# A change to a kernel

A Trainium2 kernel in Tile. Each change is traced through the code before it is run; then its result is given, and at the end why.

## The inputs

From the reference program:

~~~python
D_MODEL = 4096
BATCH = 1
SEQ = 256
DEPTH = 1
MIX_WIDTH = 2 * D_MODEL
D_SSM = MIX_WIDTH // 2
SSM_HEADDIM = 64
SSM_HEADS = D_SSM // SSM_HEADDIM
SSM_GROUPS = 8
SSM_HEADS_PER_GROUP = SSM_HEADS // SSM_GROUPS
SSM_STATE = 128
SSM_CHUNK = 128
D_XBC = D_SSM + 2 * SSM_GROUPS * SSM_STATE
D_LRU = MIX_WIDTH - D_SSM
LRU_BLOCK = 256
LRU_HEADS = D_LRU // LRU_BLOCK
LRU_C = 8.0
CONV_WIDTH = 4
NORM_EPS = 1e-5
DEEPNORM_ALPHA = (2.0 * DEPTH) ** 0.25
DEEPNORM_BETA = (8.0 * DEPTH) ** -0.25
SPLIT_SIZES = (D_SSM, D_XBC, SSM_HEADS, D_LRU, D_LRU)
SPLIT_POINTS = tuple(int(v) for v in np.cumsum(SPLIT_SIZES)[:-1])
D_IN_PROJ = sum(SPLIT_SIZES)
kernel_name = "hymba_style_ssd_rglru_deepnorm"
_first_inputs = setup_inputs
_narrow_inputs = setup_inputs
~~~

The reference program's inputs, by name, type and shape:

~~~text
x: float32 [1, 256, 4096]
w_in: float32 [1, 4096, 18496]
ssd_conv_w: float32 [1, 4, 6144]
ssd_conv_b: float32 [1, 6144]
ssd_dt_bias: float32 [1, 64]
ssd_a_log: float32 [1, 64]
ssd_d: float32 [1, 64]
ssd_norm_w: float32 [1, 4096]
lru_conv_w: float32 [1, 4, 4096]
lru_conv_b: float32 [1, 4096]
lru_wa: float32 [1, 16, 256, 256]
lru_ba: float32 [1, 16, 256]
lru_wx: float32 [1, 16, 256, 256]
lru_bx: float32 [1, 16, 256]
lru_lambda: float32 [1, 4096]
w_out: float32 [1, 8192, 4096]
ln_g: float32 [1, 4096]
ln_b: float32 [1, 4096]
~~~

## The kernel

This version passes the check below. Parts that the changes do not touch are left out, as marked.

~~~python
import contextlib
import math
import concourse.bass as bass
import concourse.tile as tile
from concourse import mybir
F32 = mybir.dt.float32
F32R = mybir.dt.float32r
I32 = mybir.dt.int32
AF = mybir.ActivationFunctionType
ALU = mybir.AluOpType
P = 128
D = 4096
S = 256
KT = D // P
NP = KT // 2
SP = (2, 4, 6, 8, 10, 12)
EPS = 1e-5
ALPHA = 2.0 ** 0.25
LAG = 3
ON_POOL = ((2, 4, 6), (1, 3))
Z0, X0, B0, C0, DT0, LX0, LG0 = 0, 4096, 8192, 9216, 10240, 10304, 14400
LCW, LCB, LBA, LBX, LLAM, SCW, SCB, SNW, MSK, NPK = 0, 128, 160, 192, 224, 256, 448, 496, 528, 534
def body(tc, xT, x, wl, ws, wz, wd, wc, wq, wg, pk, hv, ln_g, ln_b, out):
    nc = tc.nc
    act, dve, pe, pool, dma = nc.scalar, nc.vector, nc.tensor, nc.gpsimd, nc.sync.dma_start
    stack = contextlib.ExitStack()
    with stack:
        ent = stack.enter_context
        con = ent(tc.tile_pool(name="con", bufs=1))
        ap = ent(tc.tile_pool(name="ap", bufs=1))
        wp = ent(tc.tile_pool(name="wp", bufs=1))
        wk_cm = tc.tile_pool(name="wk", bufs=1)
        wk = wk_cm.__enter__()
        ps = ent(tc.tile_pool(name="ps", bufs=1, space=bass.MemoryType.PSUM))
        dram = ent(tc.tile_pool(name="dram", bufs=1, space=bass.MemoryType.DRAM))
        def bank(i, shape=(P, 512), name="acc"):
            return ps.tile(list(shape), F32, name=name, tag=f"b{i}", bufs=1)
        class Small:
            banks, n = (1, 2, 3, 7), 0
            def tile(self, shape, dtype=F32, name="mp"):
                self.n += 1
                return bank(self.banks[self.n % len(self.banks)], shape, name)
        mp = Small()
        pkt = con.tile([P, NPK], F32, name="pkt")
        hvt = con.tile([P, 3, 64], F32, name="hvt")
        ident = con.tile([P, P], F32, name="ident")
        mler = con.tile([P, P], F32R, name="mler")
        mgtr = con.tile([P, P], F32R, name="mgtr")
        mle = mler.bitcast(F32)
        mhalf = con.tile([P, 2], F32, name="mhalf")
        c8 = con.tile([P, 32], F32, name="c8")
        nc8 = con.tile([P, 32], F32, name="nc8")
        dt = con.tile([P, 2, 64], F32, name="dt")
        adh = con.tile([P, 2, 64], F32R, name="adh")
        adl = con.tile([P, 2, 64], F32R, name="adl")
        dec = con.tile([P, 64], F32, name="dec")
        ea = con.tile([P, 64], F32, name="ea")
        na = con.tile([P, 64], F32, name="na")
        def load_consts():
            dma(pkt, pk)
            for i in range(3):
                dma(hvt[:, i, :], hv[i].partition_broadcast(P))
        def make_masks():
            pool.memset(ident, 0.0)
# ... lines 65 to 72 left out
            pool.affine_select(out=mgt, in_=mgt, compare_op=ALU.is_gt, fill=0.0, base=0,
                               pattern=[[-1, P]], channel_multiplier=1)
            act.copy(mler, mle0)
            act.copy(mgtr, mgt)
        def exp_small(dst, src, n):
            xc, k, r = t2k("ex", [P, n]), t2k("ek", [P, n]), t2k("er", [P, n])
            bits = t2k("eb", [P, n], I32)
            dve.tensor_scalar(xc, src, -87.0, 89.0, op0=ALU.max, op1=ALU.min)
            dve.tensor_scalar(k, xc, math.log2(math.e), 1.5 * 2.0 ** 23, op0=ALU.mult, op1=ALU.add)
            dve.tensor_scalar(k, k, 1.5 * 2.0 ** 23, None, op0=ALU.subtract)
            dve.scalar_tensor_tensor(out=r, in0=k, scalar=-0.693359375, in1=xc, op0=ALU.mult, op1=ALU.add)
            dve.scalar_tensor_tensor(out=r, in0=k, scalar=2.12194440054690583e-4, in1=r, op0=ALU.mult, op1=ALU.add)
# ... lines 85 to 93 left out
        def softplus(dst, src, n, scale):
            def t(nm):
                return t2k(nm, [P, n])
            ax, e, z, z2, q = t("ax"), t("e"), t("z"), t("z2"), t("q")
            dve.scalar_tensor_tensor(out=ax, in0=src, scalar=-1.0, in1=src, op0=ALU.mult, op1=ALU.min)
            yield from exp_small(e, ax, n)
            dve.tensor_scalar(z2, e, 2.0, None, op0=ALU.add)
            dve.reciprocal(z, z2)
# ... lines 102 to 114 left out
        def pump():
            if 1 in state.values():
                return
            for single in (True, False):
                for q in heads:
                    if q[0] == single and not (single and hold[0]):
                        heads.remove(q)
                        state[q[1]] = 1
                        pend.append(q[2](q[1], q[3]))
                        return
        def tick():
            pump()
            for g in list(pend):
                if g not in pend:
                    continue
                try:
                    next(g)
                except StopIteration:
                    pend.remove(g)
        def flush(g):
            if g in pend:
                for _ in g:
                    pass
                pend.remove(g)
        def start(g):
            pend.append(g)
            return g
        def rawtile(shape=(P, 4, 512), name="raw"):
            return wp.tile(list(shape), F32, name=name, tag="raw", bufs=3)
        def hitile(shape=(P, 4, 512)):
            return wp.tile(list(shape), F32R, name="hi", tag="hi", bufs=3)
        def lotile(shape=(P, 4, 512)):
            return wp.tile(list(shape), F32R, name="lo", tag="lo", bufs=3)
        def rest(lo, raw, hi):
            dve.tensor_tensor(out=lo, in0=raw, in1=hi.bitcast(F32), op=ALU.subtract)
        def add(out, i0, i1):
            dve.tensor_tensor(out=out, in0=i0, in1=i1, op=ALU.add)
        def split(raw):
            hi, lo = hitile(raw.shape), lotile(raw.shape)
            act.copy(hi, raw)
            rest(lo, raw, hi)
            return hi, lo
        A = [None] * NP
        def newpair(p):
            A[p] = ap.tile([P, 8 if p in SP else 4, 2, P], F32R, name="A", tag=f"A{p}", bufs=1)
        def split_a(p, s0, raw):
            n = raw.shape[1]
            act.copy(A[p][:, s0:s0 + n, 0, :], raw)
            dve.tensor_tensor(out=A[p][:, s0:s0 + n, 1, :], in0=raw, in1=A[p][:, s0:s0 + n, 0, :].bitcast(F32),
                              op=ALU.subtract)
        def mtile(shape, dtype=F32, name="ma"):
            return wk.tile(shape, dtype, name=name, tag=tags[1], bufs=tags[2])
        def load_pair(src):
            xr = mtile([P, 4, P])
            pool.dma_start(out=xr.rearrange("p a s -> p (a s)"), in_=src)
            return xr
        def build(p, xr):
            newpair(p)
            split_a(p, 0, xr)
        def combos(p, xr):
            t = t2k("sc", [P, 4, P])
            a11, a21, a12, a22 = (xr[:, i, :] for i in range(4))
            for o, i0, i1, op in ((0, a21, a22, ALU.add), (1, t[:, 0, :], a11, ALU.subtract),
                                  (2, a21, a11, ALU.subtract), (3, a12, t[:, 1, :], ALU.subtract)):
                dve.tensor_tensor(out=t[:, o, :], in0=i0, in1=i1, op=op)
            split_a(p, 4, t)
        def three(a, p, slot, hi, lo, start, stop):
            sh, sl = A[p][:, slot, 0, :], A[p][:, slot, 1, :]
            pe.matmul(a, lhsT=sh, rhs=hi, start=start, stop=False)
            pe.matmul(a, lhsT=sh, rhs=lo, start=False, stop=False)
            pe.matmul(a, lhsT=sl, rhs=hi, start=False, stop=stop)
        tags = [10, "ma", 3]
        held = []
        def unit(prep, mm, after=None):
            ops = prep()
            drain()
            held.append((ops, mm, after))
        def drain():
            while held:
                ops, mm, after = held.pop()
                mm(ops)
                if after is not None:
                    after()
                tick()
        def cblock(chunks, banks, after, hook=None, sizes=(4,) * 8, only=None, at=(1,)):
            accs = []
            jobs = []
            k0 = 0
            for n in sizes:
                def prep(k0=k0, n=n):
                    raw = rawtile([P, n, 512]) if n > 1 else t2k("w0", [P, 1, 512])
                    dma(raw, chunks[k0 // 4][:, k0 % 4:k0 % 4 + n, :])
                    if only is not None:
                        only(k0, n)
                    return split(raw)
                def mm(ops, k0=k0, n=n):
                    hi, lo = ops
                    if not accs:
                        accs.extend(bank(i) for i in banks)
                    for k in range(n):
                        kt = k0 + k
                        for sb in range(2):
                            three(accs[sb], kt // 2, kt % 2 * 2 + sb, hi[:, k, :], lo[:, k, :],
                                  kt == 0, kt == KT - 1)
                        if kt % 2:
                            if hook is not None:
                                hook(kt // 2)
                        if k in at and k < n - 1:
                            tick()
                k0 += n
                jobs.append((prep, mm, (lambda: after(accs)) if k0 == KT else None))
            return jobs
        def run(jobs):
            for j in jobs:
                unit(*j)
        def sblock(quads, begin, after, hook=None, pre=None):
            b = {}
            final = [False]
            def get(i):
                if i not in b:
                    b[i] = bank(i - 1, name="pr")
                    return b[i], True
                return b[i], False
            for p in range(NP):
                def prep(p=p):
                    raw = rawtile()
                    dma(raw, quads[p])
                    if p not in SP:
                        return split(raw)
                    tt = rawtile(name="tt")
                    hd, ld = hitile(), lotile()
                    act.copy(hd[:, 0:3, :], raw[:, 1:4, :])
                    dve.tensor_tensor(out=tt[:, 0:2, :], in0=raw[:, 0:1, :].broadcast_to([P, 2, 512]),
                                      in1=raw[:, 1:3, :], op=ALU.subtract)
                    dve.tensor_tensor(out=tt[:, 2, :], in0=raw[:, 1, :], in1=tt[:, 1, :], op=ALU.subtract)
                    dve.tensor_tensor(out=tt[:, 3, :], in0=raw[:, 3, :], in1=tt[:, 2, :], op=ALU.subtract)
                    rest(ld[:, 0:3, :], raw[:, 1:4, :], hd[:, 0:3, :])
                    return (hd, ld) + split(tt)
                def mm(ops, p=p):
                    if p == 0 and pre is not None:
                        pre()
                    if p not in SP:
                        hi, lo = ops
                        for i, (nb, sb, h) in enumerate(((2, 0, 0), (4, 1, 0), (3, 0, 1), (8, 1, 1))):
                            a, new = get(nb)
                            for k in range(2):
                                q = 2 * k + 1 - h
                                three(a, p, 2 * k + sb, hi[:, q, :], lo[:, q, :], new and k == 0,
                                      p == NP - 1 and k == 1)
                            if i == 1:
                                tick()
                    else:
                        hd, ld, ht, lt = ops
                        for nb, slot, h, l, i in ((1, 0, hd, ld, 0), (3, 7, hd, ld, 1), (2, 2, hd, ld, 2),
                                                  (5, 4, ht, lt, 0), (7, 6, ht, lt, 1), (6, 5, ht, lt, 2),
                                                  (4, 3, ht, lt, 3)):
                            a, new = get(nb)
                            three(a, p, slot, h[:, i, :], l[:, i, :], new, p == SP[-1] and nb in (1, 5, 6, 7))
                            if nb == 2:
                                tick()
                    if hook is not None:
                        hook(p)
                    if p == SP[-1]:
                        start(begin(b, final))
                def done():
                    final[0] = True
                    if after is not None:
                        after()
                unit(prep, mm, done if p == NP - 1 else None)
        def t2k(nm, shape=None, dtype=F32):
            return wk.tile(shape or [P, 2, S], dtype, name=nm, tag="t", bufs=tags[0])
        def stage(a, tile=None):
            us = [(tile or t2k)("us", [P, 512]) for _ in range(2)]
            for sb in range(2):
                act.copy(us[sb], a[sb])
            return us
        def turn(us, c0):
            p = mp.tile([P, 2, S], F32, name="mp")
            for c in range(2):
                for sb in range(2):
                    pe.transpose(out=p[:, c, sb * P:(sb + 1) * P], in_=us[sb][:, c0 + c * P:c0 + (c + 1) * P],
                                 identity=ident)
            return p
        def conv(u, wbase, bbase, stride, chans):
            y = t2k("cv")
            for c in range(2):
                ct = chans[c]
                w = lambda j: pkt[:, wbase + j * stride + ct:wbase + j * stride + ct + 1]
                act.activation(y[:, c, :], u[:, c, :], AF.Identity, bias=pkt[:, bbase + ct:bbase + ct + 1],
                               scale=w(3))
            yield
            for c in range(2):
                ct = chans[c]
                for j in (2, 1, 0):
                    sh = 3 - j
                    o = wbase + j * stride + ct
                    dve.scalar_tensor_tensor(out=y[:, c, sh:], in0=u[:, c, :S - sh], scalar=pkt[:, o:o + 1],
                                             in1=y[:, c, sh:], op0=ALU.mult, op1=ALU.add)
                yield
            return y
        def gen_l(h, us):
            u0 = turn(us, 256)
            yield
            u = yield from conv(u0, LCW, LCB, 32, (2 * h, 2 * h + 1))
            graw = [t2k("graw") for _ in range(2)]
            for g in range(2):
                dma(graw[g], wg[h, :, g])
            uh, ul = t2k("uh", None, F32R), t2k("ul", None, F32R)
            act.copy(uh, u)
            dve.tensor_tensor(out=ul, in0=u, in1=uh.bitcast(F32), op=ALU.subtract)
            yield
            gh = wk.tile([P, 2, 2, 256], F32R, name="gh", tag="y", bufs=1)
            for g in range(2):
                act.copy(gh[:, g], graw[g])
            gl = []
            for g in range(2):
                q = wk.tile([P, 2, 256], F32R, name="gl", tag="bc", bufs=2)
                dve.tensor_tensor(out=q, in0=graw[g], in1=gh[:, g].bitcast(F32), op=ALU.subtract)
                gl.append(q)
            yield
            ps = []
            for g in range(2):
                p = mp.tile([P, 2, 256], F32, name="mp")
                for j in range(2):
                    sl = slice(j * P, (j + 1) * P)
                    for i in range(2):
                        pe.matmul(p[:, j, :], lhsT=gh[:, g, i, sl], rhs=uh[:, i, :], start=(i == 0), stop=False)
                        pe.matmul(p[:, j, :], lhsT=gh[:, g, i, sl], rhs=ul[:, i, :], start=False, stop=False)
                        pe.matmul(p[:, j, :], lhsT=gl[g][:, i, sl], rhs=uh[:, i, :], start=False, stop=(i == 1))
                ps.append(p)
                yield
            lg = turn(us, 0)
            r, gi = t2k("r"), t2k("gi")
            for g, (dst, base) in enumerate(((r, LBA), (gi, LBX))):
                for j in range(2):
                    o = base + 2 * h + j
                    act.activation(dst[:, j, :], ps[g][:, j, :], AF.Sigmoid, bias=pkt[:, o:o + 1])
# ... lines 352 to 358 left out
            if h == 0:
                while not ready:
                    next(pre)
            at, th = t2k("at"), t2k("th")
            for j in range(2):
# ... lines 364 to 382 left out
        mixd = dram.tile([2, NP, P, 2, S], F32, name="mixd")
        def gen_pre():
            load_consts()
            make_masks()
            yield
            yield from softplus(c8, pkt[:, LLAM:LLAM + 32], 32, -1.0)
            dve.tensor_scalar(nc8, c8, -8.0, None, op0=ALU.mult)
            dve.tensor_scalar(c8, c8, 8.0, None, op0=ALU.mult)
            ready.append(True)
            yield
            yield from exp_small(na, hvt[:, 1, :], 64)
        def begin_l(h):
            def f(a):
                if h == 0:
                    start(pre)
                heads.append((True, h, gen_l, stage(a, early if h == 1 else None)))
            return f
        def early(nm, shape):
            return mtile(shape, name=nm)
        def gen_ll(h, b, final):
            yield from quadrants(b, final)
            c11, c12, c21, c22 = four
            heads.append((False, h, gen_l, (c11, c21)))
            heads.append((False, h + 1, gen_l, (c12, c22)))
        four = []
        def quadrants(b, final):
            c11, c12, c21 = (mtile([P, 512], name="cc") for _ in range(3))
            c22 = wk.tile([P, 512], F32, name="cc", tag="cc", bufs=1)
            act.copy(c11, b[1])
            add(c12, c11, b[6])
            yield
# ... lines 414 to 417 left out
            yield
            while not final[0]:
                yield
            for c, nb in ((c11, 2), (c21, 4), (c12, 3), (c22, 8)):
# ... lines 422 to 425 left out
        def load_x(k0, n):
            for k in range(k0, k0 + n, 2):
                m = min(n, 2)
                xr = mtile([P, 2 * m, P])
                dma(xr.rearrange("p a s -> p (a s)").rearrange("p (k s) -> p k s", s=S),
                    xT[k // 4, :, k % 4:k % 4 + m, :])
                if k % 2 == 0:
                    newpair(k // 2)
                split_a(k // 2, k % 2 * 2, xr)
        def gen_dt(a):
# ... lines 436 to 442 left out
            p = mp.tile([P, 2, P], F32, name="mp")
# ... lines 444 to 446 left out
            rl = t2k("dtl", [P, 2, 64])
            act.copy(rl, p[:, :, 64:128])
            dve.tensor_tensor(out=raw, in0=p[:, :, 0:64], in1=rl, op=ALU.add)
            dve.tensor_tensor(out=raw, in0=raw, in1=hvt[:, 0, :].unsqueeze(1).broadcast_to([P, 2, 64]), op=ALU.add)
            yield
            fl = lambda t: t.rearrange("p a b -> p (a b)")
            yield from softplus(fl(dt), fl(raw), 128, 1.0)
            dve.scalar_tensor_tensor(out=raw, in0=dt, scalar=-1.0, in1=na.unsqueeze(1).broadcast_to([P, 2, 64]),
                                     op0=ALU.mult, op1=ALU.mult)
            dve.tensor_scalar(raw, raw, -1e36, None, op0=ALU.max)
            act.copy(adh, raw)
            dve.tensor_tensor(out=adl, in0=raw, in1=adh.bitcast(F32), op=ALU.subtract)
            for _ in range(3):
                yield
            p = mp.tile([P, 2, 64], F32, name="mp")
# ... lines 462 to 467 left out
        def dt_part(p, st):
            if p + 2 < NP:
                st[p + 2] = wk.tile([P, 2, 64], F32, name="dtw", tag="btm", bufs=2)
                dma(st[p + 2], wd[(p + 2) // 4][:, (p + 2) % 4 * 2:(p + 2) % 4 * 2 + 2, :])
            if p == 0:
                mp.banks = (1, 2, 3)
# ... lines 474 to 480 left out
            if -1 <= p < NP - 1:
                r = st.pop(p + 1)
                st["w", p + 1] = w = wk.tile([P, 2, 2, 64], F32R, name="dts", tag="cbm", bufs=2)
                act.copy(w[:, :, 0, :], r)
                dve.tensor_tensor(out=w[:, :, 1, :], in0=r, in1=w[:, :, 0, :].bitcast(F32), op=ALU.subtract)
        dts = {}
        def begin_dt():
            if "g" not in dts:
                dts["g"] = start(gen_dt(dts["a"]))
                mp.banks = (1, 2, 3, 7)
        def gen_xcombos():
            def load(i):
                p = SP[i]
                return load_pair(xT[p // 2, :, p % 2 * 2:p % 2 * 2 + 2, :].rearrange("p k s -> p (k s)"))
# ... lines 495 to 504 left out
        def head_hook(h):
            def f(p):
                if h == 3 and p == 0:
                    start(gen_xcombos())
                if h == 14 and p >= NP - 2:
                    dt_part(p - NP, dts)
                if h == 15:
                    dt_part(p, dts)
            return f
        def begin_l15(a):
            begin_l(15)(a)
            begin_dt()
        def in_source_order():
            return tc.manual_schedule(engines={mybir.EngineType.DVE, mybir.EngineType.Activation})
        def heads_first():
            while 1 in state.values() or any(not q[0] for q in heads):
                tick()
        both = ((0, 4), (5, 6))
        n = 0
        def accs():
            nonlocal n
            n += 1
            return both[(n - 1) % 2]
        pre = gen_pre()
        first = (1,) * 6 + (2,) * 13
        j0 = cblock(wl[0], accs(), begin_l(0), sizes=first, only=load_x)
        j1 = cblock(wl[1], accs(), begin_l(1), sizes=first)
        run(j for q in zip(j0, j1) for j in q)
        nl = 2
        for h in range(2, 16):
            if h % 4 > 1 or h > 13:
                run(cblock(wl[nl], accs(), begin_l(h) if h < 15 else begin_l15, hook=head_hook(h), at=(0, 2)))
                nl += 1
            elif h % 4 == 0:
                hold[0] = True
                with in_source_order():
                    sblock(wq[7 + h // 4], lambda b, f, h=h: gen_ll(h, b, f), None, pre=heads_first)
                    drain()
        bcs = {}
        def gen_bc(g, us, c0):
            for _ in range(8 if c0 else 1):
                yield
            u = turn(us, c0)
            yield
            y = yield from conv(u, SCW, SCB, 48, (32 + g, 40 + g))
            bc = wk.tile([P, 2, S], F32, name="bc", tag="bc", bufs=2)
            act.activation(bc, y, AF.Silu)
            yield
            p = mp.tile([P, 3, P], F32, name="mp")
            pe.transpose(out=p[:, 2, :], in_=bc[:, 0, 0:P], identity=ident)
            for c in range(2):
                sl = slice(c * P, (c + 1) * P)
                pe.matmul(p[:, c, :], lhsT=bc[:, 0, sl], rhs=bc[:, 1, sl], start=True, stop=True)
            btm = wk.tile([P, P], F32, name="btm", tag="btm", bufs=2)
            act.copy(btm, p[:, 2, :])
            cbm = wk.tile([P, 2, P], F32, name="cbm", tag="cbm", bufs=2)
            dve.tensor_tensor(out=cbm, in0=p[:, 0:2, :], in1=mle.unsqueeze(1).broadcast_to([P, 2, P]), op=ALU.mult)
            bcs[g] = (bc, btm, cbm)
            yield
        def gen_x(g, xb, us, c0, late):
            h0 = 8 * g + 4 * xb
            while late and hold[0]:
                yield
            for _ in range(8 if c0 else 1):
                yield
            u = turn(us, c0)
            yield
            ct = 4 * g + 2 * xb
            xc = yield from conv(u, SCW, SCB, 48, (ct, ct + 1))
            act.activation(xc, xc, AF.Silu)
            yield
            xtp = mp.tile([P, 2, 2, P], F32, name="mp")
# ... lines 577 to 581 left out
            while g not in bcs or g and g - 1 not in zdone:
                yield
            bc, btm, cbm = bcs[g]
            y = ytile(g)
            xdt = t2k("xdt", [P, 2, 4, 64])
# ... lines 587 to 600 left out
            for c in range(2):
# ... lines 602 to 608 left out
                sp = mp.tile([P, 4, P], F32, name="mp")
                fl = lambda t: t.rearrange("p a b -> p (a b)")
                pe.matmul(fl(sp), lhsT=mgtr, rhs=fl(rh), start=True, stop=False)
                pe.matmul(fl(sp), lhsT=mgtr, rhs=fl(rl), start=False, stop=True)
                L = t2k("L", [P, 4, P])
                act.activation(L, sp, AF.Exp)
                yield
                dve.tensor_tensor(out=L, in0=L, in1=cbm[:, c, :].unsqueeze(1).broadcast_to([P, 4, P]), op=ALU.mult)
                ml.append(L)
            yield
            yp = mp.tile([P, 2, 4, 64], F32, name="mp")
            sp = mp.tile([P, 2, 256], F32, name="mp")
# ... lines 621 to 624 left out
            st = t2k("st", [P, 256])
            act.copy(st, sp[:, 0, :])
            yield
            pe.matmul(sp[:, 1, :], lhsT=bc[:, 1, P:2 * P], rhs=st, start=True, stop=True)
            dve.tensor_tensor(out=ys, in0=yp, in1=ys, op=ALU.add)
            yo = t2k("yo", [P, 4, 64])
# ... lines 631 to 634 left out
        def gen_z(g, a, zs=None):
# ... lines 636 to 643 left out
            ss = wk.tile([P, 2], F32, name="ss", tag="ss", bufs=2)
            rs = wk.tile([P, 2], F32, name="rs", tag="rs", bufs=2)
# ... lines 646 to 649 left out
            dve.tensor_scalar(ss, ss, 1.0 / 512, EPS, op0=ALU.mult, op1=ALU.add)
            pool.tensor_tensor(out=rs, in0=ss, in1=mhalf, op=ALU.pow)
            yield
            for sb in range(2):
                yf = y[:, sb].rearrange("p a b -> p (a b)")
                dve.tensor_scalar(yf, yf, rs[:, sb:sb + 1], None, op0=ALU.mult)
            yield
            yield
            for sb in range(2):
                yf = y[:, sb].rearrange("p a b -> p (a b)")
                p = mp.tile([P, 4, P], F32, name="mp")
# ... lines 661 to 669 left out
            zdone.add(g)
        def gen_zz(g, b, final):
            yield from quadrants(b, final)
            c11, c12, c21, c22 = four
            start(gen_z(g, (c11, c21), (c11, c21)))
            start(gen_z(g + 1, (c12, c22), (c12, c22)))
        xg, ys, zdone, late = {g: [] for g in range(8)}, {}, set(), []
        def ytile(g):
            if g not in ys:
                ys[g] = wk.tile([P, 2, 2, 256], F32, name="y", tag="y", bufs=1)
            return ys[g]
        def settle():
            while any(q not in late for q in pend):
                tick()
        def begin_s(parts, last=False):
            def f(a):
                us = stage(a)
                for i, (g, xb) in enumerate(parts):
                    if xb is None:
                        start(gen_bc(g, us, 256 * i))
                    else:
                        xg[g].append(start(gen_x(g, xb, us, 256 * i, last)))
                        if last:
                            late.append(xg[g][-1])
            return f
        def begin_z(g):
            def f(a):
                for q in xg[g]:
                    flush(q)
                start(gen_z(g, a))
            return f
        ma = {}
        def to_lru(p):
            if p == 0:
                ma[0] = load_pair(mixd[1, 0].rearrange("p k s -> p (k s)"))
            if p + 1 < NP:
                ma[p + 1] = load_pair(mixd[1, p + 1].rearrange("p k s -> p (k s)"))
            build(p, ma.pop(p))
        for g in range(0, 8, 2):
            q = g // 2 * 3
            two = g < 6
            seq = [(ws[q], begin_s(((g, None), (g, 0)))), (ws[q + 1], begin_s(((g, 1), (g + 1, None)))),
                   (ws[q + 2], begin_s(((g + 1, 0), (g + 1, 1)), two))]
            if not two:
                seq[2:2] = [(wz[0], begin_z(g))]
                seq.append((wz[1], begin_z(g + 1)))
            for w, f in seq:
                if two and w is seq[2][0]:
                    hold[0] = True
                run(cblock(w, accs(), f, hook=to_lru if not two and w is seq[-1][0] else None))
            if two:
                with in_source_order():
                    sblock(wq[5 + g // 2], lambda b, f, g=g: gen_zz(g, b, f), None, pre=settle)
                    drain()
        spill = dram.tile([8, 2, P, 512], F32, name="spill")
        def gen_combos(half):
            def load(i):
                return load_pair(mixd[half, SP[i]].rearrange("p k s -> p (k s)"))
            nx = load(0)
            for _ in range(4):
                yield
            for i, p in enumerate(SP):
                xr = nx
                if i + 1 < len(SP):
                    nx = load(i + 1)
                combos(p, xr)
                for _ in range(4):
                    yield
        def gen_reload():
            for r in range(8):
                for sb in range(2):
                    reload(r, sb)
                yield
                yield
        def xloads(rs):
            xa = []
            for sb, r in rs:
                xa.append(t2k("xa", [P, 512]))
                pool.dma_start(out=xa[-1], in_=x[r, sb])
            return xa
        def gen_o1(r, a):
            xa = xloads(((0, r), (1, r)))
            yield
            for sb in range(2):
                dve.scalar_tensor_tensor(out=xa[sb], in0=xa[sb], scalar=ALPHA, in1=a[sb],
                                         op0=ALU.mult, op1=ALU.add)
                pool.dma_start(out=spill[r, sb], in_=xa[sb])
                yield
        def sums(b, dst, scale, tile):
            def onto(d, v):
                if scale is None:
                    add(d, d, v)
                else:
                    dve.scalar_tensor_tensor(out=d, in0=d, scalar=scale, in1=v, op0=ALU.mult, op1=ALU.add)
            u, v = tile("u"), tile("v")
            act.copy(v, b[1])
            onto(dst[0], v)
            add(u, v, b[6])
            yield
            add(v, u, b[7])
            add(u, u, b[5])
            yield
            onto(dst[1], u)
            onto(dst[2], v)
            yield
            add(v, v, b[5])
            onto(dst[3], v)
            yield
        def gen_s1(j, b, final):
            xa = xloads(((0, 2 * j), (0, 2 * j + 1), (1, 2 * j), (1, 2 * j + 1)))
            yield
            yield from sums(b, xa, ALPHA, lambda nm: t2k(nm, [P, 512]))
            while not final[0]:
                yield
            for i, nb in ((0, 2), (2, 4), (1, 3), (3, 8)):
                add(xa[i], xa[i], b[nb])
                pool.dma_start(out=spill[2 * j + i % 2, i // 2], in_=xa[i])
            yield
        run(cblock(wc[0], accs(), lambda a: start(gen_o1(0, a)),
                   hook=lambda p: start(gen_combos(1)) if p == 0 else None))
        in_order = in_source_order()
        in_order.__enter__()
        run(cblock(wc[1], accs(), lambda a: start(gen_o1(1, a))))
        def to_ssd(p):
            if p == 0:
                ma[0] = load_pair(mixd[0, 0].rearrange("p k s -> p (k s)"))
            if p + 1 < NP:
                ma[p + 1] = load_pair(mixd[0, p + 1].rearrange("p k s -> p (k s)"))
            build(p, ma.pop(p))
        fin = rg = R = Q = st = at = None
        def end_lru():
            nonlocal wk, fin, rg, st
            for q in list(pend):
                flush(q)
            wk_cm.__exit__(None, None, None)
            fin = wk = ent(tc.tile_pool(name="fin", bufs=1))
            tags[:] = 4, "t", 4
            rg = fin.tile([P, 2, D], F32, name="rg")
            st = fin.tile([P, 2, 8, 6], F32, name="bst", tag="bst", bufs=1)
        for j in range(1, 4):
            sblock(wq[j - 1], lambda b, f, j=j: gen_s1(j, b, f), end_lru if j == 3 else None,
                   hook=to_ssd if j == 3 else None)
        def gen_rows():
            nonlocal R, Q, at
            R, Q, q = (A[SP[i]][:, 4:8, :, :].rearrange("p a b s -> p (a b s)") for i in range(3))
            at = [q[:, i * P:(i + 1) * P].rearrange("p (a b) -> p a b", a=4) for i in range(2)]
            at0 = t2k("at0", [P, 4, 32])
            pool.memset(at0, 0.0)
            pool.memset(at0[:, :, 3:5], 1.0)
            for t in at:
                act.copy(t, at0)
            for q in range(2):
                G = t2k("G", [P, 512])
                pool.memset(G, 0.0)
                for j in range(4):
                    sl = slice(j * 1024 + q * 512, j * 1024 + q * 512 + 512)
                    dma(G[32 * j:32 * j + 3, :], ln_g[sl].partition_broadcast(3))
                    dma(G[32 * j + 3:32 * j + 6, :], ln_b[sl].partition_broadcast(3))
                yield
                yield
                gh, gl = t2k("Gh", [P, 512], F32R), t2k("Gl", [P, 512])
                act.copy(gh, G)
                dve.tensor_tensor(out=gl, in0=G, in1=gh.bitcast(F32), op=ALU.subtract)
                dve.tensor_scalar(gl, gl, pkt[:, MSK + 1:MSK + 2], None, op0=ALU.mult)
                dve.scalar_tensor_tensor(out=R[:, q * 512:q * 512 + 512], in0=gh.bitcast(F32),
                                         scalar=pkt[:, MSK:MSK + 1], in1=gl, op0=ALU.mult, op1=ALU.add)
                yield
        def part(sb, r):
            return rg[:, sb, r * 512:(r + 1) * 512]
        def reload(r, sb):
            pool.dma_start(out=part(sb, r), in_=spill[r, sb])
        def gcol(r):
            gc = t2k("gc", [P, 512])
            pool.dma_start(out=gc, in_=ln_g[r * 512:(r + 1) * 512].partition_broadcast(P))
            return gc
        def evac2(r, sb, a, gc):
            d = part(sb, r)
            add(d, a, d)
            yield
            dve.bn_stats(out=st[:, sb, r, :], in_=d)
            yield
            dve.tensor_tensor(out=d, in0=d, in1=gc, op=ALU.mult)
            yield
        def gen_o2(r, a):
            gc = gcol(r)
            for sb in range(2):
                yield from evac2(r, sb, a[sb], gc)
        def gen_s2(j, b, final):
            rs = [(sb, r) for sb in range(2) for r in (2 * j, 2 * j + 1)]
            dst = [part(sb, r) for sb, r in rs]
            yield from sums(b, dst, None, lambda nm: t2k(nm, [P, 512]))
            gc = [gcol(2 * j), gcol(2 * j + 1)]
            while not final[0]:
                yield
            for i, nb in ((0, 2), (2, 4), (1, 3), (3, 8)):
                add(dst[i], dst[i], b[nb])
            yield
            for i, (sb, r) in enumerate(rs):
                dve.bn_stats(out=st[:, sb, r, :], in_=dst[i])
                dve.tensor_tensor(out=dst[i], in0=dst[i], in1=gc[i % 2], op=ALU.mult)
                yield
        def finish(sb, a, gc):
            def col(nm, n=1, dtype=F32):
                return fin.tile([P, n], dtype, name=nm, tag=nm, bufs=2)
            ev = evac2(7, sb, a, gc)
            next(ev)
            next(ev)
            ag, rs, m = col("ag", 2), col("lrs"), col("lm")
            dve.bn_aggr(out=ag, in_=st[:, sb].rearrange("p a b -> p (a b)"))
            dve.tensor_scalar(rs, ag[:, 1:2], EPS, None, op0=ALU.add)
            pool.tensor_tensor(out=rs, in0=rs, in1=mhalf[:, 0:1], op=ALU.pow)
            next(ev)
            yield
            t = at[sb]
            dve.scalar_tensor_tensor(out=t[:, :, 0:2], in0=ag[:, 0:1].unsqueeze(2).broadcast_to([P, 4, 2]),
                                     scalar=-1.0, in1=rs.unsqueeze(2).broadcast_to([P, 4, 2]),
                                     op0=ALU.mult, op1=ALU.mult)
            dve.scalar_tensor_tensor(out=m, in0=ag[:, 0:1], scalar=-1.0, in1=rs, op0=ALU.mult, op1=ALU.mult)
            dve.tensor_tensor(out=t[:, :, 2], in0=m.broadcast_to([P, 4]), in1=t[:, :, 0].bitcast(F32),
                              op=ALU.subtract)
            yield
            p = mp.tile([P, P], F32, name="mp")
            pe.transpose(out=p, in_=at[sb].rearrange("p a b -> p (a b)").bitcast(F32), identity=ident)
            A6 = []
            for j in range(4):
                A6.append(Q[:, (4 * sb + j) * P:(4 * sb + j + 1) * P])
                if j == 0:
                    dve.tensor_scalar(A6[j], p, pkt[:, MSK + 2 + j:MSK + 3 + j], None, op0=ALU.mult)
                else:
                    act.activation(A6[j], p, AF.Copy, scale=pkt[:, MSK + 2 + j:MSK + 3 + j])
            yield
            for q in range(8):
                sl = slice(q * 512, (q + 1) * 512)
                p = mp.tile([P, 512], F32, name="mp")
                pe.matmul(p, lhsT=A6[q // 2], rhs=R[:, (q % 2) * 512:(q % 2) * 512 + 512], start=True, stop=True)
                if q in ON_POOL[sb]:
                    t = t2k("pc", [P, 512])
                    act.activation(rg[:, sb, sl], rg[:, sb, sl], AF.Copy, scale=rs)
                    act.copy(t, p)
                    pool.tensor_tensor(out=rg[:, sb, sl], in0=rg[:, sb, sl], in1=t, op=ALU.add)
                else:
                    dve.scalar_tensor_tensor(out=rg[:, sb, sl], in0=rg[:, sb, sl], scalar=rs, in1=p,
                                             op0=ALU.mult, op1=ALU.add)
                dma(out[sb * P:(sb + 1) * P, sl], rg[:, sb, sl])
                yield
        def first2(p):
            if p == 0:
                start(gen_combos(0))
                start(gen_reload())
        run(cblock(wc[2], (4, 5), lambda a: start(gen_o2(0, a)), hook=first2))
        run(cblock(wc[3], (0, 6), lambda a: start(gen_o2(1, a))))
        for j in (1, 2):
            sblock(wq[2 + j], lambda b, f, j=j: gen_s2(j, b, f), None)
        run(cblock(wc[4], (4, 5), lambda a: start(gen_o2(6, a)), hook=lambda p: start(gen_rows()) if p == 4 else None))
        kept, tail = {}, {}
        def half(sb, ch, ks=range(4)):
            hi, lo = kept[ch]
            for k in ks:
                kt = ch * 4 + k
                three(tail[sb], kt // 2, kt % 2 * 2 + sb, hi[:, k, :], lo[:, k, :], kt == 0, kt == KT - 1)
        def tail_job(ch):
            def prep():
                raw = rawtile()
                dma(raw, wc[5][ch])
                kept[ch] = split(raw)
            def mm(ops):
                if ch == 0:
                    mp.banks = (1, 2, 3, 4, 5, 7)
                    tail[0], tail[1] = bank(0), bank(6)
                half(0, ch)
                if 0 < ch <= 8 - LAG:
                    tick()
                    half(1, ch - 1)
            return prep, mm
        run(tail_job(ch) for ch in range(8))
        gc7 = gcol(7)
        drain()
        for q in list(pend):
            flush(q)
        def step(f, n):
            for _ in range(n):
                next(f, None)
        f0, f1 = finish(0, tail[0], gc7), finish(1, tail[1], gc7)
        step(f0, 2)
        half(1, 5)
        half(1, 6)
        step(f0, 1)
        half(1, 7, range(2))
        step(f0, 2)
        half(1, 7, range(2, 4))
        step(f1, 1)
        step(f0, 2)
        step(f1, 1)
        step(f0, 5)
        step(f1, 10)
        in_order.__exit__(None, None, None)
def kernel(x, w_in, ssd_conv_w, ssd_conv_b, ssd_dt_bias, ssd_a_log, ssd_d, ssd_norm_w, lru_conv_w, lru_conv_b,
           lru_wa, lru_ba, lru_wx, lru_bx, lru_lambda, w_out, ln_g, ln_b):
    import numpy as np
    import concourse.bacc as bacc
    from concourse.bass_utils import run_bass_kernel_spmd
    def selectors():
        row = np.arange(P) % 32
        sel = [np.isin(row, (0, 2, 3)), np.isin(row, (1, 4))] + [np.arange(P) // 32 == j for j in range(4)]
        return np.stack(sel, axis=1).astype(np.float32)
    def cols(v):
        return np.asarray(v).reshape(-1, P).T
    def chunks(w, n):
        return np.ascontiguousarray(w.reshape(-1, n, P, w.shape[1]).transpose(0, 2, 1, 3))
    x2 = np.asarray(x)[0]
    wi, wt = np.asarray(w_in)[0], np.asarray(w_out)[0]
    def quads(w):
        q = w.reshape(NP, 2, P, 2, 512)
        return np.stack([q[:, k, :, h] for k, h in ((0, 1), (0, 0), (1, 1), (1, 0))], axis=2)
    wl = [chunks(np.concatenate([wi[:, c + 256 * h:c + 256 * (h + 1)] for c in (LG0, LX0)], axis=1), 4)
          for h in (0, 1, 2, 3, 6, 7, 10, 11, 14, 15)]
    wl2 = [quads(np.concatenate([wi[:, c + 256 * h:c + 256 * (h + 1)] for h in (k, k + 1) for c in (LG0, LX0)], axis=1))
           for k in (4, 8, 12)]
    ws = []
    for g in range(0, 8, 2):
        bc = [np.concatenate([wi[:, c + P * q:c + P * (q + 1)] for c in (B0, C0)], axis=1) for q in (g, g + 1)]
        xs = [wi[:, X0 + 256 * q:X0 + 256 * (q + 1)] for q in range(2 * g, 2 * g + 4)]
        ws += [chunks(np.concatenate(q, axis=1), 4) for q in ((bc[0], xs[0]), (xs[1], bc[1]), (xs[2], xs[3]))]
    pk = np.concatenate(
        [cols(np.asarray(lru_conv_w)[0]), cols(lru_conv_b), cols(lru_ba), cols(lru_bx), cols(lru_lambda),
         cols(np.asarray(ssd_conv_w)[0]), cols(ssd_conv_b), cols(ssd_norm_w),
         selectors()], axis=1)
    ins = {
        "xT": chunks(x2.T, 4),
        "x": x2.reshape(2, P, 8, 512).transpose(2, 0, 1, 3),
        "wl": np.stack(wl),
        "ws": np.stack(ws),
        "wz": np.stack([chunks(wi[:, Z0 + 512 * g:Z0 + 512 * (g + 1)], 4) for g in (6, 7)]),
        "wd": chunks(wi[:, DT0:DT0 + 64], 8),
        "wc": np.stack([chunks(wt[D * k:D * (k + 1), 512 * r:512 * (r + 1)], 4)
                        for k, r in ((1, 0), (1, 1), (0, 0), (0, 1), (0, 6), (0, 7))]),
        "wq": np.stack([quads(wt[D * k:D * (k + 1), 1024 * j:1024 * (j + 1)])
                        for k, j in ((1, 1), (1, 2), (1, 3), (0, 1), (0, 2))]
                       + [quads(wi[:, Z0 + 512 * g:Z0 + 512 * (g + 2)]) for g in (0, 2, 4)] + wl2),
        "wg": np.stack([np.asarray(lru_wa)[0], np.asarray(lru_wx)[0]], axis=1)
        .reshape(16, 2, 2, P, 256).transpose(0, 3, 1, 2, 4),
        "pk": np.ascontiguousarray(pk),
        "hv": np.stack([np.asarray(ssd_dt_bias)[0], np.asarray(ssd_a_log)[0], np.asarray(ssd_d)[0]]),
        "ln_g": np.asarray(ln_g)[0],
        "ln_b": np.asarray(ln_b)[0],
    }
    nc = bacc.Bacc("TRN2", target_bir_lowering=False, num_devices=1)
    arrays, args = {}, []
    for name, a in ins.items():
        a = np.ascontiguousarray(a)
        arrays[f"in_{name}"] = a
        args.append(nc.dram_tensor(f"in_{name}", a.shape, mybir.dt.from_np(a.dtype), kind="ExternalInput").ap())
    args.append(nc.dram_tensor("out_0", (S, D), F32, kind="ExternalOutput").ap())
    with tile.TileContext(nc) as tc:
        body(tc, *args)
    r = run_bass_kernel_spmd(nc, [arrays], core_ids=[0])
    return r.results[0]["out_0"].reshape(1, S, D)
~~~

## The check

Each version is built for the chip and then run in the instruction-level simulator with its race detector on. The run must end, and the outputs must be finite and agree with the reference within bounds. A version can fail by a data race, a semaphore race, a deadlock, NaN or inf, wrong values, a read of memory that it has not written, or a refusal by the build. The simulator fills memory that was never written with NaN and refuses most reads of bytes that still belong to an earlier tile. Tile gives a tile its slot at its first write; tiles of one tag take their slots in the order in which the code first writes them, while other ready work may be reordered; a deadlock over slots is found when the kernel is built.

## Change 1, to the kernel above

~~~diff
--- before.py
+++ after.py
@@ -17,7 +17,7 @@
 EPS = 1e-5
 ALPHA = 2.0 ** 0.25
 LAG = 3
-ON_POOL = ((2, 4, 6), (1, 3))
+ON_POOL = ((2,), (1, 3, 5))
 Z0, X0, B0, C0, DT0, LX0, LG0 = 0, 4096, 8192, 9216, 10240, 10304, 14400
 LCW, LCB, LBA, LBX, LLAM, SCW, SCB, SNW, MSK, NPK = 0, 128, 160, 192, 224, 256, 448, 496, 528, 534
 def body(tc, xT, x, wl, ws, wz, wd, wc, wq, wg, pk, hv, ln_g, ln_b, out):
@@ -313,24 +313,29 @@
                 yield
             return y
         def gen_l(h, us):
-            u0 = turn(us, 256)
-            yield
-            u = yield from conv(u0, LCW, LCB, 32, (2 * h, 2 * h + 1))
             graw = [t2k("graw") for _ in range(2)]
             for g in range(2):
                 dma(graw[g], wg[h, :, g])
+            yield
+            u0 = turn(us, 256)
+            yield
+            cv = conv(u0, LCW, LCB, 32, (2 * h, 2 * h + 1))
+            next(cv)
+            gh = wk.tile([P, 2, 2, 256], F32R, name="gh", tag="y", bufs=1)
+            for g in range(2):
+                act.copy(gh[:, g], graw[g])
+            yield
+            gl = []
+            for g in range(2):
+                next(cv)
+                q = wk.tile([P, 2, 256], F32R, name="gl", tag="bc", bufs=2)
+                dve.tensor_tensor(out=q, in0=graw[g], in1=gh[:, g].bitcast(F32), op=ALU.subtract)
+                gl.append(q)
+                yield
+            u = yield from cv
             uh, ul = t2k("uh", None, F32R), t2k("ul", None, F32R)
             act.copy(uh, u)
             dve.tensor_tensor(out=ul, in0=u, in1=uh.bitcast(F32), op=ALU.subtract)
-            yield
-            gh = wk.tile([P, 2, 2, 256], F32R, name="gh", tag="y", bufs=1)
-            for g in range(2):
-                act.copy(gh[:, g], graw[g])
-            gl = []
-            for g in range(2):
-                q = wk.tile([P, 2, 256], F32R, name="gl", tag="bc", bufs=2)
-                dve.tensor_tensor(out=q, in0=graw[g], in1=gh[:, g].bitcast(F32), op=ALU.subtract)
-                gl.append(q)
             yield
             ps = []
             for g in range(2):
@@ -538,7 +543,7 @@
             elif h % 4 == 0:
                 hold[0] = True
                 with in_source_order():
-                    sblock(wq[7 + h // 4], lambda b, f, h=h: gen_ll(h, b, f), None, pre=heads_first)
+                    sblock(wq[8 + h // 4], lambda b, f, h=h: gen_ll(h, b, f), None, pre=heads_first)
                     drain()
         bcs = {}
         def gen_bc(g, us, c0):
@@ -719,7 +724,7 @@
                 run(cblock(w, accs(), f, hook=to_lru if not two and w is seq[-1][0] else None))
             if two:
                 with in_source_order():
-                    sblock(wq[5 + g // 2], lambda b, f, g=g: gen_zz(g, b, f), None, pre=settle)
+                    sblock(wq[6 + g // 2], lambda b, f, g=g: gen_zz(g, b, f), None, pre=settle)
                     drain()
         spill = dram.tile([8, 2, P, 512], F32, name="spill")
         def gen_combos(half):
@@ -733,7 +738,7 @@
                 if i + 1 < len(SP):
                     nx = load(i + 1)
                 combos(p, xr)
-                for _ in range(4):
+                for _ in range(4 if half else 2):
                     yield
         def gen_reload():
             for r in range(8):
@@ -854,11 +859,11 @@
             gc = gcol(r)
             for sb in range(2):
                 yield from evac2(r, sb, a[sb], gc)
-        def gen_s2(j, b, final):
-            rs = [(sb, r) for sb in range(2) for r in (2 * j, 2 * j + 1)]
+        def gen_s2(r0, b, final):
+            rs = [(sb, r) for sb in range(2) for r in (r0, r0 + 1)]
             dst = [part(sb, r) for sb, r in rs]
             yield from sums(b, dst, None, lambda nm: t2k(nm, [P, 512]))
-            gc = [gcol(2 * j), gcol(2 * j + 1)]
+            gc = [gcol(r0), gcol(r0 + 1)]
             while not final[0]:
                 yield
             for i, nb in ((0, 2), (2, 4), (1, 3), (3, 8)):
@@ -917,10 +922,8 @@
                 start(gen_combos(0))
                 start(gen_reload())
         run(cblock(wc[2], (4, 5), lambda a: start(gen_o2(0, a)), hook=first2))
-        run(cblock(wc[3], (0, 6), lambda a: start(gen_o2(1, a))))
-        for j in (1, 2):
-            sblock(wq[2 + j], lambda b, f, j=j: gen_s2(j, b, f), None)
-        run(cblock(wc[4], (4, 5), lambda a: start(gen_o2(6, a)), hook=lambda p: start(gen_rows()) if p == 4 else None))
+        for j in range(3):
+            sblock(wq[3 + j], lambda b, f, j=j: gen_s2(2 * j + 1, b, f), None)
         kept, tail = {}, {}
         def half(sb, ch, ks=range(4)):
             hi, lo = kept[ch]
@@ -930,12 +933,14 @@
         def tail_job(ch):
             def prep():
                 raw = rawtile()
-                dma(raw, wc[5][ch])
+                dma(raw, wc[3][ch])
                 kept[ch] = split(raw)
             def mm(ops):
                 if ch == 0:
                     mp.banks = (1, 2, 3, 4, 5, 7)
                     tail[0], tail[1] = bank(0), bank(6)
+                if ch == 2:
+                    start(gen_rows())
                 half(0, ch)
                 if 0 < ch <= 8 - LAG:
                     tick()
@@ -960,7 +965,9 @@
         step(f1, 1)
         step(f0, 2)
         step(f1, 1)
-        step(f0, 5)
+        step(f0, 1)
+        step(f1, 1)
+        step(f0, 4)
         step(f1, 10)
         in_order.__exit__(None, None, None)
 def kernel(x, w_in, ssd_conv_w, ssd_conv_b, ssd_dt_bias, ssd_a_log, ssd_d, ssd_norm_w, lru_conv_w, lru_conv_b,
@@ -1002,9 +1009,9 @@
         "wz": np.stack([chunks(wi[:, Z0 + 512 * g:Z0 + 512 * (g + 1)], 4) for g in (6, 7)]),
         "wd": chunks(wi[:, DT0:DT0 + 64], 8),
         "wc": np.stack([chunks(wt[D * k:D * (k + 1), 512 * r:512 * (r + 1)], 4)
-                        for k, r in ((1, 0), (1, 1), (0, 0), (0, 1), (0, 6), (0, 7))]),
-        "wq": np.stack([quads(wt[D * k:D * (k + 1), 1024 * j:1024 * (j + 1)])
-                        for k, j in ((1, 1), (1, 2), (1, 3), (0, 1), (0, 2))]
+                        for k, r in ((1, 0), (1, 1), (0, 0), (0, 7))]),
+        "wq": np.stack([quads(wt[D * k:D * (k + 1), 512 * r:512 * (r + 2)])
+                        for k, r in ((1, 2), (1, 4), (1, 6), (0, 1), (0, 3), (0, 5))]
                        + [quads(wi[:, Z0 + 512 * g:Z0 + 512 * (g + 2)]) for g in (0, 2, 4)] + wl2),
         "wg": np.stack([np.asarray(lru_wa)[0], np.asarray(lru_wx)[0]], axis=1)
         .reshape(16, 2, 2, P, 256).transpose(0, 3, 1, 2, 4),
~~~

### Trace

1. The hunks in order:
   - `ON_POOL` becomes `((2,), (1, 3, 5))`.
   - `gen_l` loads `graw` (tag `t`) first, and writes `gh` (tag `y`, one slot) and `gl` (tag `bc`, two slots) between the steps of `conv`.
   - The `wq` indices for the LRU and z quads move from 7 and 5 to 8 and 6.
   - `gen_combos(0)` yields twice per pair instead of four times.
   - `gen_s2` takes `r0`.
   - After `wc[2]` there are three `sblock`s. The cblocks on `wc[3]` (banks 0, 6) and `wc[4]` (banks 4, 5) are gone.
   - The tail reads `wc[3]`, and `gen_rows` starts at `ch == 2`.
   - The last `step` calls are split.
   - The host packs four `wc` entries and twelve `wq` entries.

2. Host indices. `wq` now holds six output quads (0 to 5), three z quads (6 to 8) and `wl2` (9 to 11).
   - `wq[8 + h // 4]` for h = 4, 8, 12 gives 9, 10, 11. `wq[6 + g // 2]` for g = 0, 2, 4 gives 6, 7, 8.
   - `gen_s1` with j = 1, 2, 3 reads entries 0 to 2, with columns from 512·2, 512·4 and 512·6 and width 1024. These are the old columns, so `spill[2 * j + ...]` still matches.
   - `wq[3 + j]` for j = 0, 1, 2 has r = 1, 3, 5, and `gen_s2(2 * j + 1, ...)` writes rows (1,2), (3,4), (5,6).
   - `wc[2]` is r = 0 and `wc[3]` is r = 7. Together rows 0 to 7 are each produced once, and `st[:, sb, r, :]` is filled for all eight before `bn_aggr`.

3. `gen_l`: does the split `conv` still finish? `conv` yields after the ScalarE pass, after c = 0 and after c = 1. The first `next(cv)` does the ScalarE pass, the two in the `g` loop do c = 0 and c = 1, and `u = yield from cv` then returns `y` at once. So `u` is complete before `act.copy(uh, u)`. `gl` reads `graw` and `gh`, both written earlier. Eight yields up to the end of the gate matmuls remain eight, so later segments keep their tick.

4. `gen_l`: can slots of `t` run out?
   - The old peak was two `us`, `cv`, two `graw`, `uh` and `ul`, which is seven.
   - The new code holds two `us`, two `graw` and `cv` (five). `graw` has its last read with the second `gl`, before `uh` and `ul`, so the next count is also five.
   - A previous head's tail could overlap the earlier `graw`. `pump` returns while `1 in state.values()`, but the lines that clear the state are left out (352 to 358, 364 to 382), so that overlap is not fully countable. The head's own peak drops by two against ten slots.

5. `gen_l`: could `bc` or `y` form a cycle, now that `gl` is written in two ticks?
   - The other user of `bc` is `gen_bc`, whose tile lives until `gen_x`. A cycle needs that tile ahead of a `gl`.
   - Old `gl` came in segment 6. Now the two come in segments 4 and 5, both earlier. A `bc` tile that falls between them would have come before both `gl` in the old order; likely the schedule of the passing code does not put one there.
   - `gh` moves from segment 6 to 3, which takes it further from the later `ytile`. Against an earlier head, the `pump` gate applies.
   - `u0` occupies its bank from segment 2 to 5 instead of 1 to 4: the same length, moved by one tick. The reads of `ident` and `pkt` still follow `pre`, which `begin_l` starts ahead of head 0.

6. `gen_combos(0)`: are all combinations written before the first `sblock` reads slots 4 to 7?
   - `first2(0)` runs at kt = 1, directly before the tick at k = 1, so that tick is number 1. `cblock` gives two ticks per unit, 16 in all.
   - Four yields come first, then a combination at ticks 5, 7, 9, 11, 13 and 15. The last, p = 12, lies inside the `wc[2]` block, before any `sblock` matmul.
   - Tag `t` now has four slots. `xr`, `nx` and `sc` make three, and `gen_o2`'s `gc` begins at tick 16.
   - `gen_reload` issues row r at tick 1 + 2r, the last at 15, so every `rg` part is written before `gen_o2` or `gen_s2` adds to it.

7. Banks: `gen_o2(0)` holds banks 4 and 5 while the first `sblock` starts.
   - p = 0 and 1 use `get` 2, 4, 3, 8, which are banks 1, 3, 2, 7. Banks 4 and 5 come at p = 2 (`nb` 5 and 6).
   - `gen_o2`'s two adds lie at its ticks 1 and 4. The ticks before p = 2's matmuls number five: one on draining the cblock, two for p = 0 and two for p = 1. Both reads therefore precede the new writes in the code, and Tile orders them.

8. Banks at the tail: `bank(0)` and `bank(6)` are taken in `mm` of ch 0. The last `gen_s2` starts after p = 12. It reads `b[1]` (bank 0) in its first tick and `b[7]` (bank 6) in its second. Five more ticks pass by the end of p = 15, so both banks are free in the code order. Banks 1, 3, 2 and 7 are read at the tick after `final`, and `mp` touches them only in `finish`.

9. `gen_rows` at ch 2: it binds `R`, `Q` and `at` in slots 4 to 7 of A[2], A[4] and A[6].
   - Every `sblock` matmul on them is emitted earlier. `half` uses slots `kt % 2 * 2 + sb`, 0 to 3, so nothing later needs the old data.
   - `t` slots: `gen_s2` reads its last `gc` in the tick in which `gen_rows` first runs, and stands ahead of it in `pend`. After that `at0`, `G`, `Gh` and `Gl` are at most four. The generator needs seven ticks. ch 2, 3 and 4 give six and ch 5 the seventh, before `gcol(7)`. R, Q and `at` are bound before `finish`.

10. `finish`: three segments and then eight q trips, 11 in all. `f0` is stepped 2+1+2+2+1+4 = 12 and `f1` 1+1+1+10 = 13, so all output slices are stored. `f1`'s first step follows the last `half(1, 7, range(2, 4))`. Each `mp` tile is read in the segment that writes it (six banks). GpSimd's add reads `t`, an SBUF copy, which respects the rule in the Trainium skill's PSUM page that GpSimd cannot touch PSUM. `pc` fits with `gc7` in four slots.

11. Values: rows 1 and 6 of the SSD half now go through the seven-product form already used for other rows, with the same hi/lo split, so the error stays of the same kind.

12. Weighing: no certain fault was found. The riskiest new access is the combinations read by the first `sblock`, closed by `for _ in range(4 if half else 2)`, which ends them at tick 15 of 16. What remains open is the slot overlap between successive heads, whose state lines are unseen. The forecast is a pass.

Verdict before the run: it passes the check (chance of passing: 83 in 100).

### Result

The version passed the check.

## Why change 1 passed

A near version deadlocked:

~~~text
DeadlockException: Deadlock detected!
Tile Gl_16936 (needed by I-16938, InstTensorTensor from kernel.py::837) is waiting for a slot of tag 't' of pool 'fin' (bufs=4); all of that tag's slots are held by G_16883, Gh_16935, gc_16840, gc_16842.
Tile raw_17063 (needed by I-17064, InstDMACopy from kernel.py::936) is waiting for a slot of tag 'raw' (without tag= or offset=, a tile's tag is its name) of pool 'wp' (bufs=3); all of that tag's slots are held by raw_16965, raw_17003, raw_17033.
If the tiles on a line above must be live at the same time, raise bufs= for their tag or give some of them another tag.
  line 1028, in kernel: with tile.TileContext(nc) as tc:
~~~

From that version to this one:

~~~diff
--- before.py
+++ after.py
@@ -924,5 +924,5 @@
         run(cblock(wc[2], (4, 5), lambda a: start(gen_o2(0, a)), hook=first2))
         for j in range(3):
-            sblock(wq[3 + j], lambda b, f, j=j: gen_s2(2 * j + 1, b, f), (lambda: start(gen_rows())) if j == 2 else None)
+            sblock(wq[3 + j], lambda b, f, j=j: gen_s2(2 * j + 1, b, f), None)
         kept, tail = {}, {}
         def half(sb, ch, ks=range(4)):
@@ -940,4 +940,6 @@
                     mp.banks = (1, 2, 3, 4, 5, 7)
                     tail[0], tail[1] = bank(0), bank(6)
+                if ch == 2:
+                    start(gen_rows())
                 half(0, ch)
                 if 0 < ch <= 8 - LAG:
~~~

The place most easily broken is tag `t` of pool `fin`, which has four slots. DVE and Activation run in source order there.

The last `gen_s2` takes two `gc` tiles. It reads `gc[0]` at its first and third trips and `gc[1]` at its second and fourth. Counting the tick after `final[0] = True` as 0, those trips fall on ticks 1 to 4.

The near version started `gen_rows` in the sblock's `after`, so its first segment fell on tick 0 and `Gh`, `Gl` on tick 2. There `G`, `Gh` and both `gc` tiles fill four slots, exactly the holders in the message. `Gl` waits for a `gc`, but the reads that free one stand after `Gl`'s subtract on DVE. DVE therefore stops. The full `raw` tag most likely follows: the tail's `split` also needs DVE.

`if ch == 2:` with `start(gen_rows())` moves the first segment to tick 4. `gen_s2` stands earlier in `pend`, so its fourth trip is emitted before `at0` and `G`, and `Gh` and `Gl` come on tick 6. The rule, from the code and the message: on an in-order engine, where a tile's slot can be freed only by instructions of that engine, they must precede its first write.

On a chip. No chip run of this version is shown, and a pass in the simulator leaves that open.

The trace in hindsight. The forecast was right. Step 9 decided it: `gen_s2` reads its last `gc` in the tick in which `gen_rows` first runs and is ahead of it in `pend`. The recount gives tick 4, and seven segments ending on tick 10, in ch 5, as stated.

Step 12 ranked the combinations riskiest, while the near failure lay in step 9's slots. Step 4 left the overlap of heads to unprinted state lines. Step 5 leaned on the passing schedule to exclude a `bc` tile between the two `gl`. The pass settles both for this build, as it does the bank hand-overs of steps 7 and 8.

To carry over. When a generator is started at a new point under in-order DVE, count, tick by tick, the slots of its tag still held by the earlier generator, and check that the reads that free them are emitted before its own first writes.
